# A change to a kernel

A Trainium2 kernel in raw Bass. Each change is traced through the code before it is run; then its result is given, and at the end why.

## The inputs

From the reference program:

~~~python
D_MODEL = 1024
BATCH = 1
SEQ = 512
DEPTH = 2
N_A_LAYERS = (DEPTH + 1) // 2
N_B_LAYERS = DEPTH - N_A_LAYERS
GDN_HEADS = 8
GDN_HEAD_DIM = 128
GDN_WIDTH = GDN_HEADS * GDN_HEAD_DIM
GDN_CONV = 4
GDN_CHUNK = 64
NSA_HEADS = 16
NSA_GROUPS = 4
NSA_HPG = NSA_HEADS // NSA_GROUPS
NSA_HEAD_DIM = 64
NSA_WIDTH = NSA_HEADS * NSA_HEAD_DIM
CMP_BLOCK = 32
CMP_STRIDE = 16
CMP_HIDDEN = 2 * NSA_HEAD_DIM
SEL_BLOCK = 64
TOP_N = 16
WINDOW = 512
Q_BLOCK = 128
N_BRANCHES = 3
N_KV_PARTS = 2 * N_BRANCHES
REL_BUCKETS = 32
REL_MAX_DIST = 128
MOE_GROUPS = 4
MOE_EXPERTS_PER_GROUP = 4
MOE_EXPERTS = MOE_GROUPS * MOE_EXPERTS_PER_GROUP
MOE_TOP_K = 2
MOE_HIDDEN = 256
DEEPNORM_ALPHA = (2 * DEPTH) ** 0.25
DEEPNORM_BETA = (8 * DEPTH) ** -0.25
LN_EPS = 1e-5
NORM_EPS = 1e-6
NEG_INF = -1e30
CHUNK = 64
EPS = 1e-6
NEG_INF_2 = -1e30
N_BRANCH = 3
BR_WIDTH = 512
SGU_BLOCK = 128
SGU_GROUPS = 8
SGU_GROUP_DIM = BR_WIDTH // SGU_GROUPS
MLA_HEADS = 8
MLA_NOPE = 64
MLA_ROPE = 32
MLA_V = 64
def setup_inputs(seed=0):
    out = dict(first_inputs(seed))
    for name, value in second_inputs(seed + 1).items():
        if name != "x":
            out[name + "_2"] = value
    return out
def setup_inputs(seed=0):
    import zlib
    import numpy as np
    out = dict(_drawn_inputs(seed))
    spreads = {}
    factors = {'gdn_norm_w': 6.586,
     'cmp_k_pos': 8.0,
     'cmp_v_pos': 2.831,
     'moe_b_grp': 3.454,
     'moe_b_rt': 6.01,
     'sgu_ln_b_2': 4.929,
     'mla_q_norm_g_2': 4.828,
     'mla_kv_norm_g_2': 3.101}
    for name, (base, spread) in spreads.items():
        noise = np.random.default_rng([zlib.crc32(name.encode()), seed]).standard_normal(out[name].shape)
        drawn = base * np.exp(spread * noise) if base else spread * noise
        out[name] = jnp.asarray(drawn.astype(out[name].dtype))
    for name, factor in factors.items():
        out[name] = (out[name] * factor).astype(out[name].dtype)
    return out
~~~

## The kernel

This version passes the check below. Parts that the changes do not touch are left out, as marked.

~~~python
import math
from contextlib import ExitStack
import concourse.bass as bass
import numpy as np
from concourse import mybir
F32 = mybir.dt.float32
F32R = mybir.dt.float32r
I32 = mybir.dt.int32
U32 = mybir.dt.uint32
ALU = mybir.AluOpType
ACT = mybir.ActivationFunctionType
AX = mybir.AxisListType
P = 128
# ... lines 14 to 23 left out
LEVELS = 7
NSA_H = 16
NSA_G = 4
# ... lines 27 to 30 left out
class Stage:
    def __init__(self, nc, name):
        self.nc, self.name, self.sems, self.ctx = nc, name, [], ExitStack()
    def sem(self, name):
        s = self.nc.alloc_semaphore(f"{self.name}_{name}")
        self.sems.append(s)
        return s
    def sb(self, name, shape, dt=F32):
        return self.ctx.enter_context(self.nc.sbuf_tensor(f"{self.name}_{name}", shape, dt))
    def ps(self, name, banks):
        return self.ctx.enter_context(self.nc.psum_tensor(f"{self.name}_{name}", [P, banks, 512], F32))
# ... lines 42 to 51 left out
        self.eng, self.sem, self.n = eng, sem, 0
# ... lines 53 to 73 left out
class WeightRun:
# ... lines 75 to 80 left out
    def attach(self, st, banks=4):
# ... lines 82 to 87 left out
                sp.wait_ge(self.s.lo_ready, (b - 1) * 2 + (2 * self.base + u + 1))
            for col, ap in self.src(b)(u):
                sp.dma_start(self.s.f[u][:, :, col:col + ap.shape[2]], ap).then_inc(self.s.loaded[u], 16)
    def hi(self, act, b, u, before=None):
        act.wait_ge(self.s.loaded[u], b * (16 * self.parts) + (self.load_base + 16 * self.parts))
        if before is not None:
            act.wait_ge(before.unit0_used if u == 0 else before.acc_ready, before.n * (1 if u == 0 else 4))
        elif not (isinstance(b, int) and b == 0):
            if u == 0:
                act.wait_ge(self.unit0_used, b)
            else:
# ... lines 99 to 106 stand in the diff
                               ALU.subtract).then_inc(self.s.lo_ready, 1)
    def unit_ready(self, pe, b, u):
        pe.wait_ge(self.s.lo_ready, b * 2 + (2 * self.base + u + 1))
# ... lines 110 to 127 stand in the diff
        for u in range(2):
            self.unit_ready(pe, b, u)
            for s in range(4):
                if u == 0 and not (isinstance(b, int) and b == 0):
                    pe.wait_ge(self.evicted, (b - 1) * 4 + (s + 1))
                for k in range(HALF):
                    for n, (w, x) in enumerate(((self.h, xh), (self.h, xl), (self.l, xh))):
                        wk, xk = w[u][:, k, :], x[:, HALF * u + k, :]
                        lhs, rhs = (wk, xk) if weights_stationary else (xk, wk[:, 0:cols])
                        mm = pe.matmul(self.acc[:, s, 0:cols], lhs[:, P * s:P * s + P], rhs,
                                       start=(u == 0 and k == 0 and n == 0),
# ... lines 139 to 143 left out
class NarrowProduct:
    def __init__(self, g, st, n):
# ... lines 146 to 150 left out
        self.loaded, self.hi, self.lo = st.sem("nw_loaded"), st.sem("nw_hi"), st.sem("nw_lo")
        self.acc_done, self.y_done, self.turned = st.sem("n_acc"), st.sem("n_copied"), st.sem("n_turned")
    def split(self, dve, count):
        dve.wait_ge(self.loaded, count)
        dve.tensor_copy(self.wh[:], self.w[:]).then_inc(self.hi, 1)
        dve.wait_ge(self.hi, 1)
        dve.tensor_tensor(self.wl[:], self.w[:], self.wh[:].bitcast(F32), ALU.subtract).then_inc(self.lo, 1)
    def multiply(self, pe):
        pe.wait_ge(self.lo, 1)
# ... lines 160 to 178 left out
def to_feature_major(g, st, src, pe_after, act_after=None):
# ... lines 180 to 197 left out
def stage_load(g, a, nxt):
    nc = g.nc
    with Stage(nc, "load") as st:
        ld = st.sem("loaded")
        turn = to_feature_major(g, st, g.h, lambda pe: pe.wait_ge(ld, 16 * 6))
        with nc.Block() as block:
            @block.sync
            def _(sp):
# ... lines 206 to 211 left out
                nxt.load_first(sp)
            @block.gpsimd
            def _(pool):
                nxt.lo_first(pool)
# ... lines 216 to 219 left out
            def _(act):
                turn[1](act)
                nxt.hi_first(act)
# ... lines 223 to 225 left out
def stage_gdn_project(g, a, run, qkvz, ab):
    nc = g.nc
    w_in = a["gdn_w_in"][0]
    with Stage(nc, "gproj") as st:
        ws = run.attach(st)
# ... lines 231 to 235 left out
        ld, zero = st.sem("small_loaded"), st.sem("zeroed")
        conv_done, silu_done, step = st.sem("conv_done"), st.sem("silu_done"), st.sem("conv_step")
        ab_done = st.sem("ab_done")
        with nc.Block() as block:
            @block.sync
            def _(sp):
                sp.dma_start(narrow.w[:], w_in[:, 4096:4112].rearrange("(k p) n -> p k n", p=P)).then_inc(narrow.loaded, 16)
                for j in range(4):
                    sp.dma_start(convw[:, :, j], a["gdn_conv_w"][0][j].rearrange("(f p) -> p f", p=P),
                                 allow_slow_non_contiguous=True).then_inc(ld, 16)
# ... lines 246 to 262 left out
            def _(act):
                def conv_block(b):
                    ws.hi(act, b + 1, 0)
                    for s in range(4):
                        act.wait_ge(ws.acc_ready, b * 4 + (s + 1))
                        if not (isinstance(b, int) and b == 0 and s < 2):
                            act.wait_ge(conv_done, b * 4 + (s - 1))
                        act.activation(padded[s % 2][:, 3:3 + T], ws.acc[:, s, :],
                                       ACT.Copy).then_inc(ws.evicted, 1)
                        if s > 0:
                            act.wait_ge(conv_done, b * 4 + s)
                            act.activation(qkvz[:, bass.ds(b * 4 + (s - 1), 1), :].rearrange("p a n -> p (a n)"),
                                           mixed[(s - 1) % 2][:], ACT.Silu).then_inc(silu_done, 1)
                    ws.hi(act, b + 1, 1)
# ... lines 277 to 282 stand in the diff
                        ws.hi(act, 7, 0)
                    for s in range(4):
                        act.wait_ge(ws.acc_ready, b * 4 + (s + 1))
                        act.activation(qkvz[:, b * 4 + s, :], ws.acc[:, s, :],
                                       ACT.Silu).then_inc(ws.evicted, 1)
                    if b == 6:
                        ws.hi(act, 7, 1)
            @block.vector
            def _(dve):
                narrow.split(dve, 16)
# ... lines 293 to 417 left out
def stage_gdn_chunks(g, a, qkvz, gt, qk_t, k_dec):
    nc = g.nc
    with Stage(nc, "gchunk") as st:
        levels = st.sb("levels", [P, LEVELS, P])
        NB = 2
        B = [{x: st.sb(f"{x}{i}", [P, TT, P]) for x in
              ("dec", "decb", "eg", "at", "m", "x", "tm", "um", "kbg", "vb")} for i in range(NB)]
        ps = [st.ps(f"ps{i}", 4) for i in range(NB)]
        ld = st.sem("loaded")
        pe_done = [st.sem(f"pe_done{i}") for i in range(NB)]
        act_done = [st.sem(f"act_done{i}") for i in range(NB)]
        dve_done = [st.sem(f"dve_done{i}") for i in range(NB)]
        L = LEVELS - 1
        N_PE, N_ACT, N_DVE = 6 + (3 * L - 1) + 1, 9 + L, 8 + (3 * L - 1) + 2
        def flat(ap):
            return ap.rearrange("p c n -> p (c n)")
        with nc.Block() as block:
# ... lines 435 to 438 left out
            def _(pe):
                def bank(i, j, c):
                    return ps[i][:, j, P * c:P * c + P]
                def front(h, i, r):
                    q, k = qkvz[:, h, :], qkvz[:, GDN_H + h, :]
                    if r:
                        pe.wait_ge(dve_done[i], N_DVE * r)
# ... lines 446 to 463 left out
                    mm.then_inc(pe_done[i], 1)
                def first_level(h, i, r):
                    b = B[i]
                    pe.wait_ge(dve_done[i], N_DVE * r + 7)
                    for c in range(TT):
                        mm = pe.matmul(bank(i, 0, c), b["m"][:, c, :], g.ident[:], start=True, stop=True)
                    mm.then_inc(pe_done[i], 1)
                    pe.wait_ge(act_done[i], N_ACT * r + 5)
                    for c in range(TT):
                        pe.transpose(bank(i, 1, c), qkvz[:, GDN_H + h, P * c:P * c + P], g.ident[:])
                    for c in range(TT):
                        mm = pe.transpose(bank(i, 2, c), qkvz[:, 2 * GDN_H + h, P * c:P * c + P], g.ident[:])
                    mm.then_inc(pe_done[i], 1)
                def level(h, i, r, lv):
                    b = B[i]
                    base_d = N_DVE * r + 8 + 3 * (lv - 1)
                    base_p = N_PE * r + 6
                    pe.wait_ge(dve_done[i], base_d + 1)
                    for c in range(TT):
                        mm = pe.matmul(bank(i, 3, c), b["m"][:, c, :], b["tm"][:, c, :], start=True, stop=True)
                    mm.then_inc(pe_done[i], 1)
                    pe.wait_ge(act_done[i], N_ACT * r + 9 + lv)
                    for c in range(TT):
                        mm = pe.matmul(bank(i, 0, c), b["x"][:, c, :], b["um"][:, c, :], start=True, stop=True)
                    mm.then_inc(pe_done[i], 1)
                    if lv < L:
                        for c in range(TT):
                            mm = pe.matmul(bank(i, 3, c), b["um"][:, c, :], b["x"][:, c, :], start=True, stop=True)
                        mm.then_inc(pe_done[i], 1)
                def back(h, i, r):
                    b = B[i]
                    pe.wait_ge(dve_done[i], N_DVE * r + 8 + 3 * L - 1)
                    for c in range(TT):
                        pe.matmul(bank(i, 1, c), b["um"][:, c, :], b["vb"][:, c, :], start=True, stop=True)
                    for c in range(TT):
                        mm = pe.matmul(bank(i, 2, c), b["kbg"][:, c, :], b["um"][:, c, :], start=True, stop=True)
                    mm.then_inc(pe_done[i], 1)
                for r in range(GDN_H // NB):
                    for i in range(NB):
                        front(NB * r + i, i, r)
                    for i in range(NB):
                        first_level(NB * r + i, i, r)
                    for lv in range(1, L + 1):
                        for i in range(NB):
                            level(NB * r + i, i, r, lv)
                    for i in range(NB):
                        back(NB * r + i, i, r)
            @block.scalar
            def _(act):
                def front(h, i, r):
                    b = B[i]
                    act.wait_ge(pe_done[i], N_PE * r + 1)
                    act.wait_ge(dve_done[i], N_DVE * r + 1)
                    act.activation(flat(b["eg"][:]), ps[i][:, 0, :], ACT.Exp).then_inc(act_done[i], 1)
                    for c in range(TT):
                        col = GDN_H * c + h
                        act.activation(b["dec"][:, c, :], b["dec"][:, c, :], ACT.Exp,
                                       bias=gt["neg_gc"][:, col:col + 1]).then_inc(act_done[i], 1)
                def turned(h, i, r):
                    b = B[i]
                    act.wait_ge(pe_done[i], N_PE * r + 6)
# ... lines 525 to 528 left out
                def level(h, i, r, lv):
                    b = B[i]
                    act.wait_ge(pe_done[i], N_PE * r + 7 + 3 * (lv - 1))
                    act.activation(flat(b["x"][:]), ps[i][:, 3, :], ACT.Copy).then_inc(act_done[i], 1)
                for r in range(GDN_H // NB):
                    for i in range(NB):
                        front(NB * r + i, i, r)
                    for i in range(NB):
                        turned(NB * r + i, i, r)
                    for lv in range(1, L + 1):
                        for i in range(NB):
                            level(NB * r + i, i, r, lv)
            @block.vector
            def _(dve):
                dve.wait_ge(ld, 16)
                def masked(t, lv):
                    return levels[:, lv:lv + 1, :].to_broadcast([P, TT, P])
                def wide(ap):
                    return ap.rearrange("p (c n) -> p c n", c=TT)
                def front(h, i, r):
                    b = B[i]
                    q = qkvz[:, h, :]
                    dve.wait_ge(pe_done[i], N_PE * r + 1)
                    dve.tensor_tensor(b["dec"][:], wide(ps[i][:, 0, :]),
                                      g.neg_below[:].unsqueeze(1).to_broadcast([P, TT, P]),
                                      ALU.add).then_inc(dve_done[i], 1)
                    dve.wait_ge(act_done[i], N_ACT * r + 5)
                    dve.wait_ge(pe_done[i], N_PE * r + 4)
                    dve.tensor_tensor(q, q, flat(b["eg"][:]), ALU.mult).then_inc(dve_done[i], 1)
                    dve.tensor_tensor(flat(b["decb"][:]), flat(b["dec"][:]), ps[i][:, 1, :],
                                      ALU.mult).then_inc(dve_done[i], 1)
                    dve.tensor_tensor(qk_t[:, h, :], flat(b["dec"][:]), ps[i][:, 3, :],
                                      ALU.mult).then_inc(dve_done[i], 1)
                    dve.wait_ge(dve_done[i], N_DVE * r + 3)
                    dve.tensor_tensor(flat(b["at"][:]), flat(b["decb"][:]), ps[i][:, 2, :],
                                      ALU.mult).then_inc(dve_done[i], 1)
                    dve.wait_ge(dve_done[i], N_DVE * r + 5)
                    dve.tensor_tensor(b["m"][:], b["at"][:], masked(b, 0), ALU.mult).then_inc(dve_done[i], 1)
                    dve.wait_ge(dve_done[i], N_DVE * r + 6)
                    dve.tensor_tensor(b["um"][:], g.ident[:].unsqueeze(1).to_broadcast([P, TT, P]), b["m"][:],
                                      ALU.subtract).then_inc(dve_done[i], 1)
                def first_level(h, i, r):
                    b = B[i]
                    dve.wait_ge(pe_done[i], N_PE * r + 5)
                    dve.tensor_tensor(b["tm"][:], g.ident[:].unsqueeze(1).to_broadcast([P, TT, P]),
                                      wide(ps[i][:, 0, :]), ALU.subtract).then_inc(dve_done[i], 1)
                def turned(h, i, r):
                    b = B[i]
                    dve.wait_ge(act_done[i], N_ACT * r + 9)
                    for c in range(TT):
                        col = GDN_H * c + h
                        dve.tensor_scalar(k_dec[:, h, P * c:P * c + P], ps[i][:, 1, P * c:P * c + P],
                                          gt["krest"][:, col:col + 1], None, ALU.mult)
                        dve.tensor_scalar(b["vb"][:, c, :], ps[i][:, 2, P * c:P * c + P],
                                          gt["beta"][:, col:col + 1], None, ALU.mult)
                def level(h, i, r, lv):
                    b = B[i]
                    base_d = N_DVE * r + 8 + 3 * (lv - 1)
                    base_p = N_PE * r + 6 + 3 * (lv - 1)
                    dve.tensor_tensor(b["m"][:], b["at"][:], masked(b, lv), ALU.mult).then_inc(dve_done[i], 1)
                    dve.wait_ge(pe_done[i], base_p + (3 if lv < L else 2))
                    dve.wait_ge(dve_done[i], base_d + 1)
                    dve.tensor_tensor(flat(b["um"][:]), flat(b["um"][:]), ps[i][:, 0, :],
                                      ALU.subtract).then_inc(dve_done[i], 1)
                    if lv < L:
                        dve.tensor_tensor(flat(b["tm"][:]), flat(b["tm"][:]), ps[i][:, 3, :],
                                          ALU.subtract).then_inc(dve_done[i], 1)
                def back(h, i, r):
                    dve.wait_ge(pe_done[i], N_PE * (r + 1))
                    dve.tensor_copy(qkvz[:, 2 * GDN_H + h, :], ps[i][:, 1, :]).then_inc(dve_done[i], 1)
                    dve.tensor_copy(qkvz[:, GDN_H + h, :], ps[i][:, 2, :]).then_inc(dve_done[i], 1)
                for r in range(GDN_H // NB):
                    for i in range(NB):
                        front(NB * r + i, i, r)
                    for i in range(NB):
                        first_level(NB * r + i, i, r)
                    for i in range(NB):
                        turned(NB * r + i, i, r)
                    for lv in range(1, L + 1):
                        for i in range(NB):
                            level(NB * r + i, i, r, lv)
                    for i in range(NB):
                        back(NB * r + i, i, r)
def stage_gdn_scan(g, a, qkvz, gt, qk_t, k_dec):
    nc = g.nc
    with Stage(nc, "gscan") as st:
        state = st.sb("state", [P, GDN_H, P])
        v_new = st.sb("v_new", [P, GDN_H, P])
        ps_p, ps_o, ps_s = st.ps("p", 2), st.ps("o", 2), st.ps("s", 2)
        zeroed, p_done, v_done = st.sem("zeroed"), st.sem("p_done"), st.sem("v_done")
        o_done, s_done, o_out, s_out = st.sem("o_done"), st.sem("s_done"), st.sem("o_out"), st.sem("s_out")
        def blk(t, h, c):
            return t[:, h, P * c:P * c + P]
        def bank(ps, h):
            return ps[:, h // 4, P * (h % 4):P * (h % 4) + P]
        with nc.Block() as block:
            @block.gpsimd
            def _(pool):
                pool.memset(state[:], 0.0).then_inc(zeroed, 1)
            @block.tensor
            def _(pe):
                pe.wait_ge(zeroed, 1)
# ... lines 631 to 682 left out
def stage_gdn_out(g, a, nxt, qkvz):
    nc = g.nc
    n = GDN_H
    with Stage(nc, "gout") as st:
# ... lines 687 to 694 left out
        with nc.Block() as block:
            @block.sync
            def _(sp):
                sp.dma_start(nw[:], a["gdn_norm_w"].rearrange("a p -> p a"),
                             allow_slow_non_contiguous=True).then_inc(ld, 16)
                nxt.load_first(sp)
            @block.scalar
            def _(act):
# ... lines 703 to 706 left out
                nxt.hi_first(act)
# ... lines 708 to 741 left out
            def _(pool):
                nxt.lo_first(pool)
# ... lines 744 to 750 left out
        ws = run.attach(st)
# ... lines 752 to 773 left out
def stage_norm(g, name, src, dst, gain, shift, eps, center, nxt=None):
    nc = g.nc
    with Stage(nc, name) as st:
# ... lines 777 to 785 left out
        with nc.Block() as block:
            @block.sync
            def _(sp):
# ... lines 789 to 791 left out
                if nxt is not None:
                    nxt.load_first(sp)
# ... lines 794 to 816 left out
            def _(act):
# ... lines 818 to 827 left out
                if nxt is not None:
                    nxt.hi_first(act)
                turn[1](act)
            @block.gpsimd
            def _(pool):
# ... lines 833 to 836 left out
                if nxt is not None:
                    nxt.lo_first(pool)
# ... lines 839 to 971 left out
def stage_experts(g, name, a, layer, rt):
# ... lines 973 to 975 left out
    with Stage(nc, name) as st:
# ... lines 977 to 1011 left out
        with nc.Block() as block:
# ... lines 1013 to 1100 left out
            def _(act):
                end = last_pair(act)
                def hi(j, b, u):
                    i = j * 2 + b
                    act.wait_ge(w_loaded[b][u], (j + 1) * (32 if u < 2 else 16))
                    if not first(i):
                        act.wait_ge((unit0_used, gu_done, y_done)[u], i)
                    act.activation(wh[u][:], wf[b][u][:], ACT.Copy).then_inc(w_hi[u], 1)
                def hi_next(j, b, u):
                    hi(j + b, 1 - b, u)
# ... lines 1111 to 1140 left out
                for u in range(3):
                    hi(0, 0, u)
# ... lines 1143 to 1146 left out
            def _(pool):
                end = last_pair(pool)
                def lo(j, b):
                    for u in (1, 2):
                        pool.wait_ge(w_hi[u], j * 2 + (b + 1))
                        pool.tensor_tensor(wl[u][:], wf[b][u][:], wh[u][:].bitcast(F32),
                                           ALU.subtract).then_inc(w_lo[u], 1)
                for b in range(2):
                    lo(0, b)
                with pool.Fori(1, end + 1) as j:
                    for b in range(2):
                        lo(j, b)
# ... lines 1159 to 1164 left out
            def _(dve):
# ... lines 1166 to 1182 left out
                def lo(j, b):
                    dve.wait_ge(w_hi[0], j * 2 + (b + 1))
                    dve.tensor_tensor(wl[0][:], wf[b][0][:], wh[0][:].bitcast(F32), ALU.subtract).then_inc(w_lo[0], 1)
# ... lines 1186 to 1191 left out
                def body(j, b, i, last_pair):
# ... lines 1193 to 1195 left out
                    if not last:
                        lo(j + b, 1 - b)
# ... lines 1198 to 1209 left out
                lo(0, 0)
# ... lines 1211 to 1271 left out
    def columns(w, c0, c1):
        def src(u):
            rows = slice(HALF * P * u, HALF * P * (u + 1))
            return [(c, w[rows, x:x + 256].rearrange("(k p) n -> p k n", p=P)) for c, x in ((0, c0), (256, c1))]
        return src
    return [(columns(w_kv, 0, 256), True), (columns(w_kv, 512, 1024), True), (columns(w_kv, 768, 1280), False),
            (columns(w_in, 0, 256), True), (columns(w_in, 512, 768), True)]
def stage_nsa_project(g, a, run, nxt, n):
    nc = g.nc
    w_in, blocks = a["nsa_w_in"][0], nsa_blocks(a)
# ... lines 1282 to 1287 stand in the diff
            @block.sync
            def _(sp):
                sp.dma_start(narrow.w[:], w_in[:, NSA_H * DH:].rearrange("(k p) n -> p k n", p=P)).then_inc(narrow.loaded, 16)
# ... lines 1291 to 1305 stand in the diff
                narrow.turn(pe)
                for b, (_, stationary) in enumerate(blocks):
                    ws.multiply(pe, b, g.xh, g.xl, stationary)
# ... lines 1309 to 1322 stand in the diff
                        act.activation(e[:].rearrange("p t n -> p (t n)"), narrow.out, ACT.Exp,
                                       scale=-1.0).then_inc(g_exp, 1)
                nxt.hi_first(act, before=ws)
            @block.vector
            def _(dve):
                link = Link(dve, step)
                narrow.split(dve, 16)
                narrow.copy(dve)
                dve.wait_ge(g_exp, 1)
                link(dve.tensor_scalar(e[:], e[:], 1.0, None, ALU.add))
                link(dve.reciprocal(n.gate[:], e[:]))
                for b in range(len(blocks)):
                    for s in range(4):
                        dve.wait_ge(ws.acc_ready, 4 * b + s + 1)
                        acc = ws.acc[:, s, :]
                        if b == 0:
                            for grp in range(2):
                                for half in range(2):
                                    ins = dve.tensor_copy(n.raw[64 * half:64 * half + 64, s // 2, 2 * (s % 2) + grp, 0:T - half],
                                                          ws.acc[64 * grp:64 * grp + 64, s, half:])
                        elif b == 1:
# ... lines 1344 to 1347 left out
                        elif b == 2:
# ... lines 1349 to 1352 left out
def stage_nsa_compress(g, a, n):
    nc = g.nc
    with Stage(nc, "ncomp") as st:
        pb = st.sb("pb", [P, 2])
        hid = st.sb("hid", [P, 2, NSA_G, N_CMP])
# ... lines 1358 to 1360 left out
        with nc.Block() as block:
            @block.tensor
            def _(pe):
                for i in range(2):
                    out = ps[:, i, 0:(NSA_G + 1) * N_CMP].rearrange("p (g n) -> p g n", n=N_CMP)
                    for c in range(16):
                        mm = pe.matmul(out, n.w1[:, i, c, :], n.raw[:, i, :, 2 * c:2 * c + 16 * (N_CMP - 1) + 1:16],
# ... lines 1368 to 1370 left out
                pe.matmul(ps[:, 2, 0:NSA_G * N_CMP], n.w2k[:].rearrange("p a d -> p (a d)"),
                          hid[:, 0].rearrange("p g n -> p (g n)"), start=True, stop=True)
                for grp in range(NSA_G):
# ... lines 1374 to 1377 left out
            def _(act):
                act.wait_ge(pb_done, 1)
                for i in range(2):
                    act.activation(hid[:, i].rearrange("p g n -> p (g n)"), ps[:, i, 0:NSA_G * N_CMP],
                                   ACT.Silu, bias=pb[:, i:i + 1]).then_inc(hid_done, 1)
            @block.vector
            def _(dve):
                dve.wait_ge(mm_hid, 1)
                dve.tensor_copy(pb[:], ps[:, 0:2, NSA_G * N_CMP]).then_inc(pb_done, 1)
                dve.wait_ge(mm_out, 1)
                dve.tensor_copy(n.kct[:].rearrange("p g n -> p (g n)"), ps[:, 2, 0:NSA_G * N_CMP]).then_inc(done, 1)
                dve.tensor_copy(n.vc[:].rearrange("p g n -> p (g n)"), ps[0:N_CMP, 3, 0:NSA_G * DH]).then_inc(done, 1)
def stage_nsa_cmp(g, a, n):
    nc = g.nc
    H4, W = 4, 16 * N_CMP
    with Stage(nc, "ncmp") as st:
# ... lines 1394 to 1400 left out
        with nc.Block() as block:
# ... lines 1402 to 1410 left out
            def _(pe):
# ... lines 1412 to 1423 left out
                for grp in range(NSA_G):
# ... lines 1425 to 1435 left out
            def _(dve):
                link = Link(dve, step)
                dve.wait_ge(ld, 16)
                for grp in range(NSA_G):
# ... lines 1440 to 1471 left out
            def _(act):
                for grp in range(NSA_G):
# ... lines 1474 to 1478 left out
def attend(g, name, heads, branches, q, k, v, bias_rows, bias_width, bias, gate, extra, finish, mask=None):
# ... lines 1480 to 1482 left out
    with Stage(nc, name) as st:
# ... lines 1484 to 1491 left out
        m_loaded, masked = st.sem("m_loaded"), st.sem("masked")
# ... lines 1493 to 1498 left out
        with nc.Block() as block:
# ... lines 1500 to 1508 left out
            def _(pool):
                if mask is not None:
                    pool.wait_ge(m_loaded, 16)
                    for h in range(heads):
                        pool.wait_ge(b_loaded[h % 2], 16 * (h // 2 + 1))
                        diag = bt[h % 2][:, 0:P]
                        pool.tensor_tensor(diag, diag, mt[:], ALU.add).then_inc(masked, 1)
# ... lines 1516 to 1569 left out
            def _(dve):
                for n in range(U + 3):
                    if n < U:
# ... lines 1573 to 1575 left out
                        else:
                            dve.wait_ge(masked, h + 1)
# ... lines 1578 to 1601 left out
class SplitOutput:
    def __init__(self, st, heads, hi, lo, factor=None):
        self.hi, self.lo, self.factor, self.heads = hi, lo, factor, heads
        self.hi_done, self.y_done = st.sem("hi_done"), st.sem("y_done")
        self.y = [st.sb(f"y{i}", [P, T]) for i in range(2)] if factor is not None else None
    def act(self, act, j, ps_o, o_done):
        if self.factor is None:
            act.wait_ge(o_done, 2 * TT * (j + 1))
            act.activation(self.hi[:, j, :], ps_o[j % 2][:, 0, :], ACT.Copy).then_inc(self.hi_done, 1)
        else:
            act.wait_ge(self.y_done, j + 1)
            act.activation(self.hi[:, j, :], self.y[j % 2][:], ACT.Copy).then_inc(self.hi_done, 1)
    def dve(self, dve, j, ps_o, o_read):
        if self.factor is None:
            dve.wait_ge(self.hi_done, j + 1)
            dve.tensor_tensor(self.lo[:, j, :], ps_o[j % 2][:, 0, :], self.hi[:, j, :].bitcast(F32),
                              ALU.subtract).then_inc(o_read, 1)
        else:
# ... lines 1620 to 1623 left out
            dve.tensor_tensor(self.lo[:, j, :], self.y[j % 2][:], self.hi[:, j, :].bitcast(F32),
# ... lines 1625 to 1645 left out
PARTS = {"b": [("mla", False), ("zb", True)],
# ... lines 1647 to 1659 left out
def stage_branch_project(g, layer, s, part, run, nxt):
    nc = g.nc
    order = PARTS[part]
    with Stage(nc, f"bproj{part}{layer}") as st:
        ws = run.attach(st)
        with nc.Block() as block:
            @block.sync
            def _(sp):
                for b in range(1, len(order)):
                    ws.load(sp, b)
                nxt.load_first(sp)
            @block.tensor
            def _(pe):
                for b, (name, stationary) in enumerate(order):
                    ws.multiply(pe, b, g.xh, g.xl, stationary, ws.cols(b))
            @block.gpsimd
            def _(pool):
                for b in range(1, len(order)):
                    ws.lo(pool, b)
                nxt.lo_first(pool)
            @block.scalar
            def _(act):
                def next_hi(b, u):
                    if b + 1 < len(order):
                        ws.hi(act, b + 1, u)
                    else:
                        nxt.hi(act, 0, u, before=ws)
                for b, (name, _) in enumerate(order):
                    next_hi(b, 0)
                    for t in range(4):
                        if name in ("za", "zb", "zc"):
                            act.wait_ge(ws.acc_ready, 4 * b + t + 1)
                            act.wait_ge(ws.evicted, 4 * b + t)
                            act.activation(s.t[name][:, t, :], ws.acc[:, t, :], ACT.Silu).then_inc(ws.evicted, 1)
                    next_hi(b, 1)
            @block.vector
            def _(dve):
                for b, (name, _) in enumerate(order):
                    for t in range(4):
                        if name in ("za", "zb", "zc"):
                            continue
                        dve.wait_ge(ws.acc_ready, 4 * b + t + 1)
                        dve.wait_ge(ws.evicted, 4 * b + t)
                        if name == "qc":
                            ins = dve.tensor_scalar(s.t[name][:, t, :], ws.acc[:, t, :], -(DH ** -0.5), None, ALU.mult)
                        elif name == "mla":
                            ins = dve.tensor_copy(s.t[name][:, t, :], ws.acc[:, t, 0:MLA_COLS])
                        else:
# ... lines 1708 to 1793 left out
def stage_latent(g, a, layer, s):
    nc = g.nc
    x = s.t["mla"]
    with Stage(nc, f"mla{layer}") as st:
# ... lines 1798 to 1808 left out
        ld, step, sq_done, rooted, zeroed = (st.sem(z) for z in ("loaded", "step", "squared", "rooted", "zeroed"))
# ... lines 1810 to 1814 left out
        with nc.Block() as block:
# ... lines 1816 to 1832 left out
            def _(pool):
                pool.memset(kr[:, :, 0:64], 0.0).then_inc(zeroed, 1)
# ... lines 1835 to 1887 left out
            def _(dve):
# ... lines 1889 to 1891 left out
                dve.wait_ge(zeroed, 1)
# ... lines 1893 to 1950 left out
def stage_merge(g, a, layer, s, run, nxt):
    nc = g.nc
    wb = a["w_branch_2"][layer]
    with Stage(nc, f"merge{layer}") as st:
        ws = run.attach(st)
# ... lines 1956 to 1964 left out
        with nc.Block() as block:
            @block.sync
            def _(sp):
                for n in range(3):
                    sp.dma_start(gb[:, n, :], a["gate_b_2"][layer][n].rearrange("(k p) -> p k", p=P),
                                 allow_slow_non_contiguous=True).then_inc(ld, 16)
# ... lines 1971 to 1977 left out
                nxt.load_first(sp)
            @block.tensor
            def _(pe):
                for r in range(6):
                    yh, yl = s.yh[r // 2], s.yl[r // 2]
                    ws.multiply(pe, r, g.xh, g.xl, True)
                    pe.wait_ge(lo_ready, r + 1)
                    for f in range(4):
                        if r > 0:
                            pe.wait_ge(b_out, 4 * (r - 1) + f + 1)
                        for k in range(HALF):
                            for m, (w, y) in enumerate(((wh, yh), (wh, yl), (wl, yh))):
                                mm = pe.matmul(ps_b[:, f, :], w[:, k, P * f:P * f + P], y[:, k, :],
                                               start=(k == 0 and m == 0), stop=(k == HALF - 1 and m == 2))
                        mm.then_inc(b_ready, 1)
            @block.gpsimd
            def _(pool):
                for r in range(6):
                    if r > 0:
                        ws.lo(pool, r)
                    pool.wait_ge(hi_ready, r + 1)
                    pool.tensor_tensor(wl[:], wf[:], wh[:].bitcast(F32), ALU.subtract).then_inc(lo_ready, 1)
                nxt.lo_first(pool)
            @block.scalar
            def _(act):
                act.wait_ge(ld, 48)
                def next_hi(r, u):
                    if r + 1 < 6:
                        ws.hi(act, r + 1, u)
                    else:
                        nxt.hi(act, 0, u, before=ws)
                for r in range(6):
                    n, j = r // 2, r % 2
                    act.wait_ge(loaded, 16 * (r + 1))
                    if r > 0:
                        act.wait_ge(b_ready, 4 * r)
                    act.activation(wh[:], wf[:], ACT.Copy).then_inc(hi_ready, 1)
                    next_hi(r, 0)
                    for f in range(4):
                        act.wait_ge(ws.acc_ready, 4 * r + f + 1)
                        if r > 0:
                            act.wait_ge(b_out, 4 * (r - 1) + f + 1)
                        act.activation(gate[:, f, :], ws.acc[:, f, :], ACT.Sigmoid,
                                       bias=gb[:, n, 4 * j + f:4 * j + f + 1]).then_inc(ws.evicted, 1)
                    next_hi(r, 1)
# ... lines 2023 to 2045 left out
def stage_branch_out(g, a, layer, run, nxt, store):
    nc = g.nc
    with Stage(nc, f"bout{layer}") as st:
        ws = run.attach(st)
# ... lines 2050 to 2054 left out
        with nc.Block() as block:
            @block.sync
            def _(sp):
                sp.dma_start(gain[:], rows_of(a["post_g_2"], layer * D, D)).then_inc(ld, 16)
                ws.load_rest(sp)
                if nxt is not None:
                    nxt.load_first(sp)
# ... lines 2062 to 2066 left out
            @block.tensor
            def _(pe):
                over(pe, 2, lambda b: ws.multiply(pe, b, g.xh, g.xl, False))
            @block.gpsimd
            def _(pool):
                ws.lo_rest(pool)
                if nxt is not None:
                    nxt.lo_first(pool)
            @block.scalar
            def _(act):
                def next_hi(b, u):
                    if b == 0:
                        ws.hi(act, 1, u)
                    elif nxt is not None:
                        nxt.hi(act, 0, u, before=ws)
                for b in range(2):
                    next_hi(b, 0)
                    for t in range(TT):
                        n = 4 * b + t
                        act.wait_ge(ws.evicted, n + 1)
                        if n > 0:
                            act.wait_ge(squared, n)
                        act.activation(junk[:], y[:, t, 512 * b:512 * b + 512], ACT.Square,
                                       accum_out=ms[:, b, t:t + 1]).then_inc(squared, 1)
                    if b == 0:
                        next_hi(b, 1)
                act.wait_ge(summed, 1)
                act.activation(root[:], ms[:, 0, :], ACT.Sqrt, scale=1.0 / D, bias=g.eps6[:]).then_inc(rooted, 1)
                next_hi(1, 1)
            @block.vector
            def _(dve):
                def body(b):
                    for t in range(TT):
                        dve.wait_ge(ws.acc_ready, b * 4 + (t + 1))
                        dve.tensor_copy(y[:, t, bass.ds(b * 512, 512)], ws.acc[:, t, :]).then_inc(ws.evicted, 1)
                over(dve, 2, body)
                dve.wait_ge(squared, 2 * TT)
                dve.tensor_tensor(ms[:, 0, :], ms[:, 0, :], ms[:, 1, :], ALU.add).then_inc(summed, 1)
                dve.wait_ge(rooted, 1)
                dve.reciprocal(inv[:], root[:]).then_inc(inverted, 1)
                dve.wait_ge(inverted, 1)
                dve.wait_ge(ld, 16)
                for t in range(TT):
# ... lines 2110 to 2116 left out
def branch_layer(g, a, layer, runs, nxt, store):
    nc = g.nc
    with ExitStack() as part:
        def psb(name, shape, dt=F32, ctx=part):
            return ctx.enter_context(nc.sbuf_tensor(f"br{layer}_{name}", shape, dt))
# ... lines 2122 to 2149 left out
    stage_branch_out(g, a, layer, runs["out"], nxt, store)
# ... lines 2151 to 2196 left out
def nsa_layer(g, a, run, out_run):
    nc = g.nc
    with ExitStack() as part:
        n = Globals()
        def psb(name, shape):
            return part.enter_context(nc.sbuf_tensor("nsa_" + name, shape, F32))
        n.qt, n.kt = psb("qt", [P, NSA_H // 2, T]), psb("kt", [P, 2, NSA_G, T])
        n.v, n.gate = psb("v", [P, TT, 2 * NSA_G * DH]), psb("gate", [P, TT, 3 * NSA_H])
        n.kct, n.vc = psb("kct", [P, NSA_G, N_CMP]), psb("vc", [N_CMP, NSA_G, DH])
        with ExitStack() as inner:
            n.raw, n.w1, n.w2k, n.w2v = (inner.enter_context(nc.sbuf_tensor("nsa_" + x, shape, F32)) for x, shape in
                                         (("raw", [P, 2, NSA_G + 1, T]), ("w1", [P, 2, 16, P]),
# ... lines 2209 to 2217 left out
def moe_layer(g, a, layer):
    nc = g.nc
    with ExitStack() as part:
        rt = Globals()
        def psb(name, shape, dt=F32):
            return part.enter_context(nc.sbuf_tensor(f"rt{layer}_{name}", shape, dt))
# ... lines 2224 to 2228 left out
def ffn_norm(g, a, layer, nxt):
    stage_norm(g, f"ffn_ln{layer}", g.h, g.h, (a["ln_ffn_g"], layer * D), (a["ln_ffn_b"], layer * D), LN_EPS, True, nxt)
def program(nc, a, dump=None, stop=None):
    with ExitStack() as ctx:
        g = Globals()
        g.nc = nc
        def sb(name, shape, dt=F32):
            return ctx.enter_context(nc.sbuf_tensor(name, shape, dt))
# ... lines 2237 to 2266 left out
        with ExitStack() as part:
            def psb(name, shape, dt=F32):
                return part.enter_context(nc.sbuf_tensor(name, shape, dt))
# ... lines 2270 to 2336 left out
~~~

## The check

Each version is built for the chip and then run in the instruction-level simulator with its race detector on. The run must end, and the outputs must be finite and agree with the reference within bounds. A version can fail by a data race, a semaphore race, a deadlock, NaN or inf, wrong values, a read of memory that it has not written, or a refusal by the build. The simulator fills memory that was never written with NaN and refuses most reads of bytes that still belong to an earlier tile. The race detector takes semaphore waits and drains, with what follows from them, as order. Queue order serves between TensorE's matmuls and transposes, except in the row-tile case below; on another engine it does not order a compute instruction's write after an earlier compute instruction's read, whatever the distance. It also counts as data races, when nothing orders them, two engines on one PSUM bank and 32-partition quadrant, reads included; two matmuls from different row tiles of one tiling mode into one bank and quadrant; and two Pool instructions in which different Q7 cores both read or both write the same 16 partitions, the cores being counted from each operand's start partition. A wait on an engine's compute instruction covers its earlier compute instructions. Most reads of SBUF or PSUM bytes last written under another tensor's name are refused, padding included.

## Change 1, to the kernel above

~~~diff
--- before.py
+++ after.py
@@ -99,8 +99,8 @@
                 act.wait_ge(self.acc_ready, b * 4)
         act.activation(self.h[u][:, :, 0:self.cols(b)], self.s.f[u][:, :, 0:self.cols(b)],
                        ACT.Copy).then_inc(self.s.hi_ready, 1)
-    def lo(self, pool, b):
-        for u in range(2):
+    def lo(self, pool, b, units=(0, 1)):
+        for u in units:
             pool.wait_ge(self.s.hi_ready, b * 2 + (2 * self.base + u + 1))
             pool.tensor_tensor(self.l[u][:, :, 0:self.cols(b)], self.s.f[u][:, :, 0:self.cols(b)],
                                self.h[u][:, :, 0:self.cols(b)].bitcast(F32),
@@ -110,18 +110,19 @@
     def load_first(self, sp):
         self.load(sp, 0)
     def hi_first(self, act, before=None):
-        for u in range(2):
-            self.hi(act, 0, u, before)
+        self.hi(act, 0, 0, before)
     def lo_first(self, pool):
-        self.lo(pool, 0)
+        self.lo(pool, 0, (0,))
     def load_rest(self, sp):
         with sp.Fori(1, self.n) as b:
             self.load(sp, b)
     def hi_rest(self, act):
+        self.hi(act, 0, 1)
         with act.Fori(1, self.n) as b:
             for u in range(2):
                 self.hi(act, b, u)
     def lo_rest(self, pool):
+        self.lo(pool, 0, (1,))
         with pool.Fori(1, self.n) as b:
             self.lo(pool, b)
     def multiply(self, pe, b, xh, xl, weights_stationary, cols=512):
@@ -277,6 +278,7 @@
                     act.wait_ge(conv_done, b * 4 + 4)
                     act.activation(qkvz[:, bass.ds(b * 4 + 3, 1), :].rearrange("p a n -> p (a n)"),
                                    mixed[1][:], ACT.Silu).then_inc(silu_done, 1)
+                ws.hi(act, 0, 1)
                 over(act, 6, conv_block)
                 for b in (6, 7):
                     if b == 6:
@@ -1282,6 +1284,7 @@
     with Stage(nc, "nproj") as st:
         ws = run.attach(st)
         narrow = NarrowProduct(g, st, 3 * NSA_H)
+        pos_t, pos_loaded = st.sb("pos", [P, 2, 16]), st.sem("pos_loaded")
         e = st.sb("e", [P, TT, 48])
         c_loaded, g_exp, step, zeroed = st.sem("cmp_loaded"), st.sem("g_exp"), st.sem("step"), st.sem("zeroed")
         with nc.Block() as block:
@@ -1291,15 +1294,14 @@
                 for b in range(1, len(blocks)):
                     ws.load(sp, b)
                 nxt.load_first(sp)
-                sp.wait_ge(zeroed, 1)
                 for i, x in enumerate("kv"):
                     pos = a[f"cmp_{x}_pos"].rearrange("l d -> (l d)").rearrange("(c p) -> p c", p=P)
-                    sp.dma_start(n.raw[:, i, NSA_G, 0:32:2], pos, allow_slow_non_contiguous=True).then_inc(c_loaded, 16)
+                    sp.dma_start(pos_t[:, i, :], pos, allow_slow_non_contiguous=True).then_inc(pos_loaded, 16)
                     sp.dma_start(n.w1[:, i], a[f"cmp_{x}_w1"].rearrange("(c p) n -> p c n", p=P)).then_inc(c_loaded, 16)
                 for half in range(2):
                     sp.dma_start(n.w2k[:, half, :], a["cmp_k_w2"]).then_inc(c_loaded, 16)
                 sp.dma_start(n.w2v[:], a["cmp_v_w2"]).then_inc(c_loaded, 16)
-                sp.wait_ge(c_loaded, 16 * 7)
+                sp.wait_ge(c_loaded, 16 * 5)
             @block.tensor
             def _(pe):
                 narrow.multiply(pe)
@@ -1309,14 +1311,18 @@
             @block.gpsimd
             def _(pool):
                 pool.memset(n.raw[:, :, NSA_G, :], 0.0).then_inc(zeroed, 1)
+                ws.lo(pool, 0, (1,))
                 for b in range(1, len(blocks)):
                     ws.lo(pool, b)
+                pool.wait_ge(zeroed, 1)
+                pool.wait_ge(pos_loaded, 32)
+                pool.tensor_copy(n.raw[:, :, NSA_G, 0:32:2], pos_t[:]).then_inc(zeroed, 1)
                 nxt.lo_first(pool)
             @block.scalar
             def _(act):
                 for b in range(len(blocks)):
-                    if b > 0:
-                        for u in range(2):
+                    for u in range(2):
+                        if (b, u) != (0, 0):
                             ws.hi(act, b, u)
                     if b == 0:
                         act.wait_ge(narrow.turned, 1)
~~~

### Trace

1. The diff, hunk by hunk.
 - `lo` gains `units=(0, 1)`. It touches `l[u]`, `s.f[u]`, `h[u]`, `hi_ready`, `lo_ready`.
 - `hi_first` and `lo_first` handle unit 0 only. `hi_rest` and `lo_rest` gain unit 1 of block 0 at their head.
 - `stage_gdn_project`: Activation gains `ws.hi(act, 0, 1)` before `over(act, 6, conv_block)`.
 - `stage_nsa_project`: new SBUF `pos_t` [P, 2, 16] (128 bytes a partition) and semaphore `pos_loaded`. SP loses its wait on `zeroed`, the pos DMAs go to `pos_t`, and the final `c_loaded` constant drops from 112 to 80.
 - Same stage, Pool: `ws.lo(pool, 0, (1,))`, two waits, and a `tensor_copy` from `pos_t` into `n.raw[:, :, NSA_G, 0:32:2]`. Activation: the loop now runs `hi` for every (b, u) but (0, 0).

2. Counting contract of a run. With B = 2 * base, unit u of block b is the (B + 2b + u + 1)-th increment of both `hi_ready` and `lo_ready`. Before the change, a preceding stage brought both to B + 2. After `hi_first` and `lo_first`, both stand at B + 1. Each consumer must therefore add hi(0, 1) and lo(0, 1) before any block 1 unit. If the preceding stage calls `nxt.hi(act, 0, u, before=ws)` for both units, `hi_ready` is at B + 2 but `lo_ready` is still at B + 1.

3. `stage_gdn_project`. Activation runs `ws.hi(act, 0, 1)`: `loaded[1]` is awaited, and the `before is None` branch with b an int 0 waits on nothing else. Then `conv_block(0)` runs hi(1, 0) as increment B + 3. The order is right. Pool's lines are among those left out (246 to 262), so whether they call `lo_rest` cannot be read. If they do, lo(0, 1) precedes block 1.

4. Does hi(0, 1) without `before` overwrite `h[1]` while the earlier run's matmuls read it? For `nsa_project` handing to its `nxt`, the dropped wait was `before.acc_ready` ≥ 4n. The write now sits in the following stage's block, on the far side of the earlier `nc.Block()`. The earlier stage's DVE loop also waits for `acc_ready` up to 4b + s + 1 for every block, so the last matmuls finish before that stage's DVE program does. No overlap is visible in the printed lines.

5. `stage_nsa_project`, pos path. The five remaining `c_loaded` DMAs are `w1` twice, `w2k` twice and `w2v` once: 16 * 5 = 80, which matches. `pos_loaded` receives 2 * 16 = 32, and Pool waits for exactly 32, so both have landed. Source `pos_t[:]` is [P, 2, 16]; the destination slice 0:32:2 is 16 columns for two i, the same shape. Both are SBUF, legal for Pool. The memset of `n.raw[:, :, NSA_G, :]` is ordered before the copy by `pool.wait_ge(zeroed, 1)`. DVE writes the group indices 0 to 3 there in the b = 0 lines.
 Could Pool and SP wait on each other? SP issues the pos DMAs after `nxt.load_first(sp)`, which can only depend on lo increments of this run. Pool makes all of those before its wait on `pos_loaded`. The suspicion closes.

6. Same stage, hi and lo order. Activation: b = 0 gives (0, 1), then the gate work, then (1, 0), (1, 1), up to (4, 1). Pool: memset, (0, 1), then blocks 1 to 4. Five blocks give ten increments counting (0, 0). hi(1, 0) waits `unit0_used` ≥ 1 and hi(1, 1) waits `acc_ready` ≥ 4. Both follow from PE's block 0, whose unit 1 is now supplied. This closes.

7. `stage_branch_out`. Pool calls `ws.lo_rest(pool)`, now with lo(0, 1). Activation starts at `ws.hi(act, 1, u)` and never does hi(0, 1). Its predecessor `stage_merge` calls `nxt.hi(act, 0, u, before=ws)` for both u, if the merge's `nxt` is this run. The counts then agree: hi at B + 2, lo brought to B + 2 here.

8. `stage_branch_project` is not in the diff. Its Pool lines are `for b in range(1, len(order)): ws.lo(pool, b)`, then `nxt.lo_first(pool)`. Its Activation starts with `next_hi(0, 0)`, which is `ws.hi(act, 1, 0)`. Neither engine handles (0, 1). Where does unit 1 of block 0 come from?
 The `lo_first` of whichever stage precedes it is now unit 0 only, and every printed handover on Pool is `nxt.lo_first(pool)`. So lo(0, 1) is made nowhere for this run.

9. Trip by hand for part "b", whose order starts mla, zb, fed by a norm stage through `hi_first` and `lo_first`: `hi_ready` = `lo_ready` = B + 1.
 - PE, b = 0: `unit_ready(pe, 0, 0)` needs B + 1 and passes. Four slices of unit 0 run. `unit_ready(pe, 0, 1)` needs B + 2.
 - SP, `ws.load(sp, 1)`: unit 0 needs `lo_ready` ≥ B + 1 and passes; unit 1 needs B + 2 and stops.
 - Activation: hi(1, 0) sees `loaded[0]` and `unit0_used` ≥ 1, and raises `hi_ready` to B + 2. The name mla gives Activation no eviction, so hi(1, 1) comes next and waits for `loaded[1]` of block 1, which SP never issues.
 - Pool: lo(1, 0) waits `hi_ready` ≥ B + 3. It stands at B + 2 for ever.
 - DVE waits `acc_ready` ≥ 1, which needs PE's unit 1.
 All five stand. That is a closed cycle on every schedule.

10. Does another feed change this? If the predecessor gives both hi units (`nxt.hi` for u = 0 and 1), `hi_ready` starts at B + 2 and hi(1, 0) makes B + 3. Pool's lo(1, 0) then raises `lo_ready` to B + 2 and PE's wait for (0, 1) is met by the wrong increment. PE would multiply with an `l[1]` never computed for this block. `stage_merge` has this form: `if r > 0: ws.lo(pool, r)` with `nxt.hi` before it. That would be wrong values or a race, but it lies after the first branch projection.

11. Which feed does the first branch projection have? The calls in `program` and `branch_layer` are left out. The stages that feed both hi units are the branch stages themselves. The first branch projection is preceded by something outside them, and the printed outside feeders (`stage_load`, `stage_norm`, `stage_gdn_out`, `stage_nsa_project`) all use `hi_first`. So the trip of step 9 applies to it.

12. Ranking. The gdn and nsa edits balance as far as printed. The unedited `stage_branch_project` lacks hi(0, 1) and lo(0, 1), and its first instance stops with PE, SP, Activation, Pool and DVE all waiting. The miscounted lo in `stage_merge` is reached only later. The forecast is a hang, with a wrong increment meeting a wait as the lesser possibility.

Verdict before the run: it deadlocks (chance of passing: 3 in 100).

### Result

The version deadlocked.

~~~text
DeadlockException: Deadlock detected!
simulate(): machine quiescent with 43 timeline(s) still parked — deadlock:
  core 0 I-11132: parked on SemWait { wait: SyncWait { sync_type: semaphore, id: 103, ant_name: Some("branch_weights_w_lo_ready"), wait_mode: sem_ge_imm, wait_value: Some(2), wait_reg: None }, receive_overhead_ns: 0 }
  core 0 I-11189: parked on SemWait { wait: SyncWait { sync_type: semaphore, id: 103, ant_name: Some("branch_weights_w_lo_ready"), wait_mode: sem_ge_imm, wait_value: Some(2), wait_reg: None }, receive_overhead_ns: 29 }
~~~

## Trying a fix

Steps 8 and 9 found it. With base 0, `branch_weights_w_lo_ready` at 2 is SP's `load(sp, 1)` for unit 1 and `unit_ready(pe, 0, 1)`, likely I-11132 and I-11189. Branch consumers need unit 1; branch feeders must hand over unit 0 only, since feeds likely mix.

~~~diff
--- before.py
+++ after.py
@@ -1681,4 +1681,5 @@
             @block.gpsimd
             def _(pool):
+                ws.lo(pool, 0, (1,))
                 for b in range(1, len(order)):
                     ws.lo(pool, b)
@@ -1689,6 +1690,7 @@
                     if b + 1 < len(order):
                         ws.hi(act, b + 1, u)
-                    else:
-                        nxt.hi(act, 0, u, before=ws)
+                    elif u == 0:
+                        nxt.hi_first(act, before=ws)
+                ws.hi(act, 0, 1)
                 for b, (name, _) in enumerate(order):
                     next_hi(b, 0)
@@ -2000,6 +2002,5 @@
             def _(pool):
                 for r in range(6):
-                    if r > 0:
-                        ws.lo(pool, r)
+                    ws.lo(pool, r, (0, 1) if r > 0 else (1,))
                     pool.wait_ge(hi_ready, r + 1)
                     pool.tensor_tensor(wl[:], wf[:], wh[:].bitcast(F32), ALU.subtract).then_inc(lo_ready, 1)
@@ -2011,6 +2012,7 @@
                     if r + 1 < 6:
                         ws.hi(act, r + 1, u)
-                    else:
-                        nxt.hi(act, 0, u, before=ws)
+                    elif u == 0:
+                        nxt.hi_first(act, before=ws)
+                ws.hi(act, 0, 1)
                 for r in range(6):
                     n, j = r // 2, r % 2
@@ -2084,6 +2086,7 @@
                     if b == 0:
                         ws.hi(act, 1, u)
-                    elif nxt is not None:
-                        nxt.hi(act, 0, u, before=ws)
+                    elif nxt is not None and u == 0:
+                        nxt.hi_first(act, before=ws)
+                ws.hi(act, 0, 1)
                 for b in range(2):
                     next_hi(b, 0)
~~~

Every printed feeder now leaves `hi_ready` and `lo_ready` at B + 1, and each branch consumer adds unit 1 before block 1, so the waits for 2 are met and no unit is counted twice. `stage_branch_out` already has its lo in `lo_rest`. The risks are a left-out stage with its own handover, and the late write of `h[1]`, which rests on the end of the previous block as order. No space is added. Chance of passing: 84 in 100.

The patched version passed the check.

The pass confirms that unit 1 was missing in the branch stages and that the counts now agree; the patched version was not run on a chip. It cures the fault and keeps the change's split. The branch feeders give up rounding the next run's unit 1 early. That feeds "likely mix" rested on left-out calls. No hunk was tested alone, and the printed lines show no other place to mend.

## Why change 1 failed

A `wait_ge` above every count that its increments can reach never ends; that follows from the code. A chip would hang too (not run); the Trainium skill's page on debugging hangs names unsatisfiable semaphore waits as a cause. Before the change, the same loops from block 1 were safe because the earlier stage prepared both units of block 0.

The trace in hindsight. The forecast of a deadlock was right. Steps 8 and 9 decided it, and both hold. Part "b" in step 9 and the feed in step 11 rested on left-out calls; the parked value 2 supports a start at 1, but names no part. Step 3 left the Pool lines of `stage_gdn_project` open; the patch touched nothing in that stage and the version passed, so they did not need mending. Step 10's wrong increment in `stage_merge` was never shown by a run. The patched version shuts it out: `stage_merge` now makes both unit 1 calls, and the branch stages hand over unit 0 alone.

To carry over. When a shared hand-over helper is cut to do less, visit every stage that consumes it and every stage that hands over without it, unedited ones included, and recount each semaphore from the reduced starting value to the first wait on the dropped unit.
